# A change to a kernel

A Trainium2 kernel in raw Bass. Each change is traced through the code before it is run; then its result is given, and at the end why.

## The inputs

From the reference program:

~~~python
D_MODEL = 1024
BATCH = 1
SEQ = 512
DEPTH = 2
N_A = DEPTH // 2
N_B = DEPTH - N_A
HEAD_DIM = 64
MEM_LEN = 256
N_MEM_HEADS = 4
MEM_WIDTH = N_MEM_HEADS * HEAD_DIM
MIX_WIDTH = D_MODEL - MEM_WIDTH
CONV_CH = MIX_WIDTH
CONV_WIDTH = 31
N_FOX_HEADS = MIX_WIDTH // HEAD_DIM
D_FF = 2816
FFN_CONV_WIDTH = 3
BLOCK_Q = 128
RMS_EPS = 1e-6
LN_EPS = 1e-5
GRID_W = 64
CHUNK = 128
Q_BLOCK = 128
D_A = D_MODEL // 2
H_A = 8
HD_A = D_A // H_A
D_B = D_MODEL // 2
H_B = D_B // HEAD_DIM
KV_HEADS = 2
Q_PER_KV = H_B // KV_HEADS
D_KV = KV_HEADS * HEAD_DIM
ROPE_AXIS_DIM = HEAD_DIM // 2
ROPE_THETA = 10000.0
EPS = 1e-6
SPLITS = (D_A, D_A, D_A, D_B, D_KV, D_KV, D_B)
D_IN = sum(SPLITS)
D_MIX = D_A + D_B
_drawn_inputs = setup_inputs
def setup_inputs(seed=0):
    out = dict(first_inputs(seed))
    for name, value in second_inputs(seed + 1).items():
        if name != "x":
            out[name + "_2"] = value
    return out
def setup_inputs(seed=0):
    import zlib
    import numpy as np
    out = dict(_drawn_inputs(seed))
    spreads = {}
    factors = {'ln_b': 2.724, 'g_mem': 6.029, 'ln_a_b_2': 3.948, 'q_norm_g_2': 8.0, 'k_norm_g_2': 8.0}
    for name, (base, spread) in spreads.items():
        noise = np.random.default_rng([zlib.crc32(name.encode()), seed]).standard_normal(out[name].shape)
        drawn = base * np.exp(spread * noise) if base else spread * noise
        out[name] = __import__('jax').numpy.asarray(drawn.astype(out[name].dtype))
    for name, factor in factors.items():
        out[name] = (out[name] * factor).astype(out[name].dtype)
    return out
~~~

## The kernel

This version passes the check below. Parts that the changes do not touch are left out, as marked.

~~~python
from contextlib import ExitStack
import concourse.bass as bass
from concourse import mybir
P = 128
T = 512
TM = 256
D = 1024
KT = D // P
HD = 64
MIX = 768
MT = MIX // P
CW = 31
Q = 32
NQ = P // Q
PE_TAPS = (16, 16, 16, 16, 16, 24)
DVE_TAPS = tuple(CW - n for n in PE_TAPS)
ROOT_BITS = float(0x5F3759DF)
ROOT_SCALE = -1.0 / 8192
DFF = 2816
FT = DFF // P
QT = T // P
UNIT = KT * P
SLOTS = 4
LINE = 256
AHEAD = SLOTS - 1
N_FOX = 12
N_MEM = 4
N_GQA = 8
DA = 512
AT = DA // P
RMS_EPS = 1e-6
LN_EPS = 1e-5
EPS_2 = 1e-6
NEG = -1e30
UP_UNITS = 2 * FT
DOWN_PER_TILE = 3
DOWN_UNITS = DOWN_PER_TILE * KT
U_MEM0 = 0
U_QM0 = U_MEM0 + 4
U_GLU = U_QM0 + 2
U_MEM1 = U_GLU + 2 * MT
U_OUT0 = U_MEM1 + 4
U_UP0 = U_OUT0 + KT
U_DN0 = U_UP0 + UP_UNITS
U_B = U_DN0 + DOWN_UNITS
QM_UNIT, Q_UNIT, F_UNIT = 0, 2, 2 + MT
K_UNIT = (9, 10, 12, 14, 16, 18)
V_UNIT = (11, 13, 15, 17, 19, 20)
B_UNITS = F_UNIT + 1 + 2 * MT
U_OUT1 = U_B + B_UNITS
U_UP1 = U_OUT1 + KT
U_DN1 = U_UP1 + UP_UNITS
U_IN2 = U_DN1 + DOWN_UNITS
IN2_UNITS = DFF // P
ATT_FIRST = 9
STEP = 6
A_AT = [divmod(16 + 39 * i // 9, KT) for i in range(10)]
B_AT = [(3 + i, 4) for i in range(8)]
B_AT += [divmod(11 * KT + 40 * p // 3 + q, KT) for p in range(MT) for q in (0, 3, 6, 10)]
B_LATE = 7
L2_UNITS = IN2_UNITS + KT
UNITS = U_IN2 + 2 * L2_UNITS
def accs_before(u):
    n = u
    for first in (U_DN0, U_DN1):
        inside = min(max(u - first, 0), DOWN_UNITS)
        n -= inside - inside // DOWN_PER_TILE
    return n
PARAMS = {}
def _place_params():
    at = 0
    for name, n in (("g_mem", KT), ("g_mix0", KT), ("g_mix1", KT), ("b_glu", 2 * MT), ("w_dw_a", MT * CW),
                    ("b_dw_a", MT), ("ln_g", MT), ("ln_b", MT), ("g_kv", KT), ("b_f", 1), ("g_ffn0", KT),
                    ("g_ffn1", KT), ("w_dw_f0", 2 * FT * 3), ("w_dw_f1", 2 * FT * 3), ("b_dw_f0", 2 * FT),
                    ("b_dw_f1", 2 * FT), ("g_final", KT), ("pre_g0", KT), ("pre_g1", KT), ("post_g0", KT),
                    ("post_g1", KT), ("lna_g0", AT), ("lna_g1", AT), ("lna_b0", AT), ("lna_b1", AT),
                    ("qn0", 1), ("qn1", 1), ("kn0", 1), ("kn1", 1)):
        PARAMS[name] = at
        at += n
    return at
N_PARAMS = _place_params()
FIRST_PARAMS = 2 * KT
N_CONSTS = 4 * P + 2 + N_FOX + Q
class Tally:
    def __init__(self, sem, engine):
        self.sem, self.engine, self.n, self.at = sem, engine, 0, 0
    def did(self, ins):
        self.n += 1
        ins.then_inc(self.sem, 1)
        return ins
    def wait(self):
        self.engine.wait_ge(self.sem, self.at + self.n)
    def link(self, ins):
        self.did(ins)
        self.wait()
def two_blocks(nc, wstream, xT, memT, params, consts, rope, wsT, sbT, post_rows, out):
    f32, f32r, bf16 = mybir.dt.float32, mybir.dt.float32r, mybir.dt.bfloat16
    i32 = mybir.dt.int32
    ALU = mybir.AluOpType
    ACT = mybir.ActivationFunctionType
    AX = mybir.AxisListType
    MUL, ADD, SUB = ALU.mult, ALU.add, ALU.subtract
    ctx = ExitStack()
    with ctx:
        start = (nc.sbuf_base + 31) // 32 * 32
        cursor = [start]
        def put(name, shape, dt, at=None):
            size = 4 if dt != bf16 else 2
            for n in shape[1:]:
                size *= n
            size = (size + 31) // 32 * 32
            where = cursor[0] if at is None else at
            if at is None:
# ... lines 114 to 159 left out
        def region():
            at = [h0]
            def take(name, shape, dt=f32):
# ... lines 163 to 165 left out
                t = put(name, shape, dt, at[0])
                at[0] += (n + 31) // 32 * 32
                assert at[0] <= h0 + 2 * FT * T * 4
                return t
            take.at = lambda: at[0]
# ... lines 171 to 186 left out
        squares_at = take.at()
        glu = take("glu", [P, MT, T + CW - 1])
        conv = take("conv", [P, MT, T])
        x_sq = put("x_sq", [P, KT, T], f32, squares_at)
        mem_sq = put("mem_sq", [P, KT, TM], f32, squares_at + KT * T * 4)
        assert squares_at + KT * (T + TM) * 4 <= take.at()
        qm0 = take("qm0", [P, 2, T])
        mem_kv0 = take("mem_kv0", [P, 4, TM])
        vm0 = take("vm0", [P, 2, TM])
        pt0_at = take.at()
        pt0 = [take(f"pt0_{i}", [P, 2, T]) for i in range(2)]
        part = [put(f"part{i}", [P, T], f32, pt0_at + i * T * 4) for i in range(NQ)]
        sqm_sum = take("sqm_sum", [P, TM])
        rstd_m = take("rstd_m", [P, TM])
        gate = [take(f"gate{i}", [P, T]) for i in range(2)]
        diag = [take(f"diag{i}", [P, max(PE_TAPS), Q]) for i in range(2)]
        chain = [take(f"chain{i}", [P, T]) for i in range(2)]
        take = region()
        qf = take("qf", [P, MT, T])
        kf = take("kf", [P, MT, T])
        vst = [take(f"vst{i}", [P, T]) for i in range(2)]
        vf = take("vf", [P, QT, MIX])
        qm1 = take("qm1", [P, 2, T])
        vm1 = take("vm1", [P, 2, TM])
        pt1 = [[take(f"pt1_{n}_{i}", [P, QT, T]) for i in range(2)] for n in range(2)]
        fl = [take(f"fl{i}", [P, T]) for i in range(4)]
        gates = take("gates", [P, T], f32r)
        take = region()
        q_stack = [[put("q_stack10", [P, T], f32r, take.at())]]
        qk = take("qk", [P, 5, T])
        vch = take("vch", [P, T])
        vtok = take("vtok", [P, QT, P])
        va = take("va", [P, AT, T])
        ua = take("ua", [P, AT, T])
        q_stack.insert(0, [put(f"q_stack0{e}", [P, T], f32r, take.at() + e * T * 4) for e in range(2)])
        ga = take("ga", [P, 2, T])
        gb = take("gb", [P, AT, T])
        va_tok = take("va_tok", [P, QT, DA])
        sq_qk = take("sq_qk", [P, 5, T])
        sum_va, rstd_va, sq_va = sq_qk[:, 0, :], sq_qk[:, 1, :], [sq_qk[:, 2, :], sq_qk[:, 3, :]]
        ws_sb = take("ws_sb", [P, N_GQA, P])
        sb_sb = take("sb_sb", [P, AT, P])
        k_lo = put("k_lo", [P, 2, T], f32r, take.at())
        rope_sb = take("rope_sb", [P, 2, T])
        q_stack[1].append(put("q_stack11", [P, T], f32r, take.at()))
        roped = take("roped", [P, T])
        pt2 = [take(f"pt2_{i}", [P, QT, T]) for i in range(2)]
        def o_sb(m):
            return pt2[m // QT][:, m % QT, :]
        banks = ctx.enter_context(nc.psum_tensor("banks", [P, 8, T], f32))
        two_banks = [banks[:, 2 * i:2 * i + 2, :] for i in range(4)]
        bank = [two_banks[i // 2][:, i % 2, :] for i in range(8)]
        acc = bank[0:2]
        b_stat, b_cast = bank[2], bank[3]
        b_s = [bank[0], bank[1], bank[4], bank[5]]
        b_vt = [bank[6], bank[7]]
        b_rot = bank[2:4]
        b_mix = bank[7]
        b_turn = [bank[7], bank[6]]
# ... lines 246 to 251 stand in the diff
        TURNED_LAST = QT - 1 + KT - HEAD_BANKS + 1
        LAST_BANKS = (bank[2], bank[3], bank[5], bank[6], bank[7])
        def turned_head(k):
            return bank[2 + k % HEAD_BANKS][:, 0:HEAD]
        def turned_last(k):
            n = len(LAST_BANKS)
            return LAST_BANKS[k % n][:, k // n * P:k // n * P + P]
        b_first = bank[2:6]
        b_second = [bank[6], bank[7], bank[0], bank[1]]
        g_post = qk[:, 0:2, :]
        def x_tokens(q, c):
            return x[:, QT * c:QT * c + QT, q * P:(q + 1) * P]
        def w_rows(w, slot, half):
            return w[slot][:].rearrange("p k c -> p (k c)")[:, half * T:(half + 1) * T]
        def sem(name):
            return ctx.enter_context(nc.semaphore(name))
        consts_in = sem("consts_in")
        gains_in = sem("gains_in")
        params_in = sem("params_in")
        ln_squared = sem("ln_squared")
        first_squared = sem("first_squared")
        first_summed = sem("first_summed")
        ln_rows_up = sem("ln_rows_up")
        ln_rows_down = sem("ln_rows_down")
        x_in = [sem(f"x_in{i}") for i in range(4)]
        mem_in = [sem("mem_in0"), sem("mem_in1")]
        l2_in = sem("l2_in")
        unit_in = [sem(f"unit_in{s}") for s in range(SLOTS)]
        unit_hi = sem("unit_hi")
        unit_lo = sem("unit_lo")
        unit_used = sem("unit_used")
        acc_free = sem("acc_free")
        consts_b = sem("consts_b")
        g_in_ok = sem("g_in_ok")
        split_hi = sem("split_hi")
        split_lo = sem("split_lo")
        squared = sem("squared")
        sq_added = sem("sq_added")
        stat_up = sem("stat_up")
        stat_inv = sem("stat_inv")
        cast_up = sem("cast_up")
        cast_down = sem("cast_down")
        x_new = sem("x_new")
        sum_up = sem("sum_up")
        dve_did = sem("dve_did")
        act_did = sem("act_did")
        memsplit_hi = sem("memsplit_hi")
        memsplit_lo = sem("memsplit_lo")
        gate_ok = sem("gate_ok")
        glu_ok = sem("glu_ok")
        diag_ok = sem("diag_ok")
        part_up = sem("part_up")
        part_down = sem("part_down")
        fold_up = sem("fold_up")
        conv_down = sem("conv_down")
        s_sum = sem("s_sum")
        s_norm = sem("s_norm")
        s_act = sem("s_act")
        s_cent = sem("s_cent")
        vt_up = sem("vt_up")
        vt_down = sem("vt_down")
        at_s = sem("at_s")
        at_max = sem("at_max")
        at_exp = sem("at_exp")
        at_inv = sem("at_inv")
        at_p = sem("at_p")
        at_t = sem("at_t")
        at_pt_even = sem("at_pt_even")
        at_pt_odd = sem("at_pt_odd")
        at_o = sem("at_o")
        f_act = sem("f_act")
        f_done = sem("f_done")
        tap_mid = sem("tap_mid")
        tap0 = sem("tap0")
        taps = sem("taps")
        silu_g = sem("silu_g")
        h_mul = sem("h_mul")
        h_hi = sem("h_hi")
        h_lo = sem("h_lo")
        q_sq = sem("q_sq")
        q_gain = sem("q_gain")
        rot_up = sem("rot_up")
        rope_ok = sem("rope_ok")
        head_scale = sem("head_scale")
        qk_hi = sem("qk_hi")
        qk_lo = sem("qk_lo")
        ga_silu = sem("ga_silu")
        gb_silu = sem("gb_silu")
        tok_up = sem("tok_up")
        tok_down = sem("tok_down")
        z_up = sem("z_up")
        z_down = sem("z_down")
        ya_ok = sem("ya_ok")
        o_down = sem("o_down")
        yb_ok = sem("yb_ok")
        xs_free = sem("xs_free")
        out_done = sem("out_done")
        o_ready = sem("o_ready")
        ss_ok = sem("ss_ok")
        x_ss_ok = sem("x_ss_ok")
        turned = sem("turned")
        post_in = sem("post_in")
        xt_up = sem("xt_up")
        xt_down = sem("xt_down")
        class Attention:
            pass
        attentions = []
        def attention(name, heads, causal, q_of, k_of, v_of, pt, keys, gates, tile0, read, banks=tight):
            a = Attention()
            a.s, a.t, a.o = banks
            a.name, a.heads, a.causal, a.keys, a.gates, a.tile0 = name, heads, causal, keys, gates, tile0
            a.pts = pt
            a.q_of, a.k_of, a.v_of = q_of, k_of, v_of
            a.n = heads // 2 * QT
            a.i0 = sum(b.n for b in attentions)
            a.p0 = sum(b.heads // 2 for b in attentions)
            a.read, a.scale_rows, a.stacked = read, False, False
            attentions.append(a)
            return a
        def pt_of(a, p):
            return a.pts[(a.p0 + p) % len(a.pts)]
        def half(h):
            return slice(HD * (h % 2), HD * (h % 2) + HD)
        def mem_attention(name, qm, kv, vm, pt, read, banks=tight):
            return attention(
                name, N_MEM, False,
                lambda h, qt: qm[half(h), h // 2, qt * P:(qt + 1) * P],
                lambda h, nk: kv[half(h), h // 2, 0:nk],
# ... lines 380 to 386 stand in the diff
            lambda h, qt: qf[half(h), h // 2, qt * P:(qt + 1) * P],
            lambda h, nk: kf[half(h), h // 2, 0:nk],
            lambda h, kt: vf[:, kt, h * HD:(h + 1) * HD], pt1, T, gates, 0,
            lambda p: (o_down, 4 + p + 1) if p < MT - 2 else (split_lo, KT * SP_YF + 2 + p + 1), spaced)
        att_g = [attention(
            f"gqa{l}", N_GQA, False,
            lambda h, qt: qk[half(h), h // 2, qt * P:(qt + 1) * P],
            lambda h, nk: qk[half(h), 4, 0:nk],
            lambda h, kt: vtok[:, kt, HD * (h % 2):HD * (h % 2) + HD], [pt2], T, None, AT,
            lambda p, l=l: (yb_ok, AT * l + p + 1), spaced) for l in range(2)]
        for a in att_g:
            a.scale_rows = True
            a.stacked = True
        def keys_of(a, qt):
            return (qt + 1) * P if a.causal else a.keys
        def steps_in(j):
            first = KT * (j - ATT_FIRST)
            return [(STEP * s - first, s) for s in range(att_g[0].n + 2) if 0 <= STEP * s - first < KT]
        def b_block(i):
            return (att_m1, i) if i < att_m1.n else (att_f, i - att_m1.n)
        B_BLOCKS = att_m1.n + att_f.n
        def b_pair(i):
            p = (i - B_LATE) // QT
            if i < B_LATE or (i - B_LATE) % QT:
                return None
            return (att_m1, p) if p < 2 else (att_f, p - 2)
        def a_steps(j, k):
            return [i for i, at in enumerate(A_AT) if at == (j, k)]
        def b_steps(j, k):
            return [i for i, at in enumerate(B_AT) if at == (j, k)]
        def pair_ended(s):
            return (s - 5) // QT if s >= 5 and (s - 5) % QT == 0 else None
        NORMS = [("mem", KT, D, RMS_EPS), ("x", KT, D, RMS_EPS), ("ln", MT, MIX, LN_EPS), ("f0", KT, D, RMS_EPS),
                 ("b", KT, D, RMS_EPS), ("f1", KT, D, RMS_EPS), ("fin", 2 * KT, D, RMS_EPS)]
        for l in range(2):
            NORMS += [(f"pre{l}", 0, D, EPS_2), (f"ln{l}", AT, DA, EPS_2)]
        norm_at = {}
        count = 0
        for n, (name, tiles, _, _) in enumerate(NORMS):
            norm_at[name] = (n, count)
            count += tiles if name not in ("mem", "x", "ln") else 0
        STATS = ["mem", "x", "ln", "f0", "b", "f1", "fin", "pre0", "qk0", "ln0", "pre1", "qk1", "ln1"]
        stat_no = {name: i for i, name in enumerate(name for name in STATS if name != "pre0")}
        stat_no["pre0"] = stat_no["fin"]
        up_no = {name: i for i, name in enumerate(name for name in STATS if name not in ("pre0", "pre1"))}
        cast_no = {}
        count = 0
        for name in STATS:
            cast_no[name] = count
            count += 1
# ... lines 437 to 443 left out
        def _(sp):
# ... lines 445 to 480 left out
        def _(pool):
# ... lines 482 to 506 left out
            def diagonals(t):
                if t >= 2:
                    pool.wait_ge(part_up, NQ * (t - 1))
                n, w0 = PE_TAPS[t], PARAMS["w_dw_a"] + t * CW + DVE_TAPS[t]
# ... lines 511 to 524 left out
            for j in range(2 * MT):
                low((U_GLU + j + AHEAD) % SLOTS, U_GLU + j + AHEAD)
                for k in range(KT):
                    for i in a_steps(j, k):
                        if i < att_m0.n:
                            scale_block(att_m0, i)
# ... lines 531 to 539 left out
            for l in range(2):
                u0 = U_IN2 + l * L2_UNITS
                for j in range(ATT_FIRST, IN2_UNITS):
                    low((u0 + j + AHEAD) % SLOTS, u0 + j + AHEAD)
                    for _, i in steps_in(j):
# ... lines 545 to 548 left out
        def _(act):
            A = nc.scalar.activation
            own = Tally(act_did, act)
# ... lines 552 to 691 left out
            def mem_values_down(t):
                act.wait_ge(vt_up, VT_M0 + 2)
                values_down(VT_M0 + t, vm0[:, :, t * P:(t + 1) * P],
# ... lines 695 to 704 left out
            for j in range(2 * MT):
# ... lines 706 to 709 left out
                if j == 2:
                    exponentials(att_m0, 0)
# ... lines 712 to 715 left out
                for k in range(KT):
                    for i in a_steps(j, k):
                        if 0 < i < att_m0.n:
                            exponentials(att_m0, i)
                        if 1 <= i <= att_m0.n:
                            odd_down(att_m0, i - 1)
            gate_sigmoid(MT - 1)
            high_for(U_MEM1)
            for p in range(2):
                tile_free(XF_A, U_MEM1 - 1, p)
                act.wait_ge(o_down, p + 1)
                A(xs_hi[:, p, :], qm0[:, p, :], ACT.Copy).then_inc(split_hi, 1)
# ... lines 728 to 732 left out
            for t in range(MT):
                act.wait_ge(s_cent, t + 1)
                A(glu[:, t, 0:T], conv[:, t, :], ACT.Square).then_inc(ln_squared, 1)
# ... lines 736 to 739 left out
            for t in range(MT):
# ... lines 741 to 744 left out
                own.link(A(conv[:, t, :], conv[:, t, :], ACT.Silu, scale=col("ln_g", t), bias=col("ln_b", t)))
                if t == 0:
                    act.wait_ge(unit_used, U_MEM1)
                A(xs_hi[:, 2 + t, :], conv[:, t, :], ACT.Copy).then_inc(split_hi, 1)
# ... lines 749 to 753 left out
            def y_high(k):
                tile_free(XF_KV, U_B + B_UNITS - 1, k)
                act.wait_ge(o_down, 2 + k + 1)
# ... lines 757 to 800 left out
            for l in range(2):
# ... lines 802 to 863 left out
                for j in range(3, IN2_UNITS):
# ... lines 865 to 878 left out
                    for n, (_, i) in enumerate(steps_in(j)):
# ... lines 880 to 957 left out
        def _(dve):
            V = nc.vector
            own = Tally(dve_did, dve)
# ... lines 961 to 980 left out
            def add_square(name, k):
# ... lines 982 to 989 left out
                else:
                    dve.wait_ge(sq_added, base + last + 1)
                    V.tensor_tensor(sums[:], sums[:], src, ADD).then_inc(sq_added, 1)
            def invert(name):
# ... lines 994 to 996 left out
                else:
                    w = QT
                    _, _, channels, eps = NORMS[norm_at[name][0]]
# ... lines 1000 to 1014 left out
                own.link(V.tensor_scalar(m, sums, 1.0 / channels, eps, MUL, ADD))
                if name == "fin":
                    own.link(V.tensor_scalar(r[:, 0:QT], m[:, 0:QT], EPS_2, None, MUL))
                    own.link(V.scalar_tensor_tensor(out=m[:, QT:w], in0=sums[:, QT:w], scalar=1.0 / channels,
                                                    in1=r[:, 0:QT], op0=MUL, op1=ADD))
                own.link(V.tensor_scalar(t.bitcast(i32), m.bitcast(i32), 1, None, ALU.arith_shift_right))
                own.link(V.tensor_scalar(r.bitcast(i32), t.bitcast(i32), -1.0, ROOT_BITS, MUL, ADD))
                for step in range(3):
                    own.link(V.tensor_tensor(t, m, r, MUL))
                    own.link(V.scalar_tensor_tensor(out=t, in0=t, scalar=-0.5, in1=r, op0=MUL, op1=MUL))
                    ins = V.scalar_tensor_tensor(out=r, in0=t, scalar=1.5, in1=r, op0=ADD, op1=MUL)
                    if step < 2:
                        own.link(ins)
# ... lines 1028 to 1039 left out
            def residual(first, name, no, gain):
                for m in range(KT):
# ... lines 1042 to 1048 left out
                    V.tensor_tensor(x[:, m, :], x[:, m, :], src[:], ADD).then_inc(acc_free, 1)
# ... lines 1050 to 1065 left out
            def maxima(a, i):
# ... lines 1067 to 1073 left out
                if a.scale_rows:
                    own.link(V.tensor_reduce(nraw[:], scores_of, AX.X, ALU.max, negate=True))
# ... lines 1076 to 1103 left out
            def ffn(l, up, dn, name):
# ... lines 1105 to 1107 left out
                own.link(V.memset(u_g[:, 0:2], 0.0))
                V.memset(u_v[:, 0:2], 0.0).then_inc(h_lo, 1)
                dve.wait_ge(h_lo, pairs0 + l + 1)
                def pair_down(g, j, banks):
# ... lines 1112 to 1116 left out
                    for e, (src, dst) in enumerate(((u_g, t_g), (u_v, t_v))):
                        ch = pair + e * FT
                        dve.wait_ge(tap0, n * 2 + (e + 1))
                        V.scalar_tensor_tensor(out=dst[:], in0=src[:, 1:1 + T],
                                               scalar=par[:, bass.ds(ch * 3 + (w0 + 1), 1)], in1=dst[:],
                                               op0=MUL, op1=ADD).then_inc(tap_mid, 1)
                        dve.wait_ge(tap_mid, n * 2 + (e + 1))
                        V.scalar_tensor_tensor(out=dst[:], in0=src[:, 0:T],
                                               scalar=par[:, bass.ds(ch * 3 + w0, 1)], in1=dst[:],
                                               op0=MUL, op1=ADD).then_inc(taps, 1)
# ... lines 1127 to 1138 left out
                for m in range(KT):
                    dve.wait_ge(unit_used, dn + (m + 1) * DOWN_PER_TILE)
                    V.tensor_tensor(x[:, m, :], x[:, m, :], acc[(accs_before(dn) + m) % 2][:],
                                    ADD).then_inc(acc_free, 1)
# ... lines 1143 to 1151 left out
            def layer_norm(name, base, src, n, total=b_vt[1], copies=1):
                dve.wait_ge(sum_up, base[0] + 1)
                for t in range(n):
                    V.scalar_tensor_tensor(out=src[:, t, :], in0=total[:], scalar=-1.0 / (n * P * copies), in1=src[:, t, :],
                                           op0=MUL, op1=ADD).then_inc(s_cent, 1)
            def weight_low(u):
                dve.wait_ge(unit_hi, u + 1)
                dve.wait_ge(unit_lo, u)
                V.tensor_tensor(w_lo[u % SLOTS][:].rearrange("p k c -> p (k c)"), raw[u % SLOTS][:],
                                w_hi[u % SLOTS][:].rearrange("p k c -> p (k c)").bitcast(f32),
                                SUB).then_inc(unit_lo, 1)
            def mem_down(dst, j, first, src):
                dve.wait_ge(unit_used, first + j // 2 * 2 + 2)
                V.tensor_tensor(dst[:, j, :], src[:, j % 2 * TM:j % 2 * TM + TM], rstd_m[:], MUL).then_inc(acc_free, 1)
            dve.wait_ge(gains_in, 16)
            for k in range(KT):
                dve.wait_ge(memsplit_hi, k + 1)
                V.scalar_tensor_tensor(out=mem_lo[:, k, :], in0=memx[:, k, :], scalar=col("g_mem", k),
                                       in1=mem_hi[:, k, :].bitcast(f32), op0=MUL, op1=SUB).then_inc(memsplit_lo, 1)
            weight_low(1)
            weight_low(2)
            dve.wait_ge(first_squared, KT)
            V.tensor_reduce(sqm_sum[:], mem_sq[:].rearrange("p k t -> p t k"), AX.X, ADD).then_inc(first_summed, 1)
            for k in range(KT):
                dve.wait_ge(split_hi, KT * SP_A + k + 1)
                V.scalar_tensor_tensor(out=xs_lo[:, k, :], in0=x[:, k, :], scalar=col("g_mix0", k),
                                       in1=xs_hi[:, k, :].bitcast(f32), op0=MUL, op1=SUB).then_inc(split_lo, 1)
            weight_low(5)
            invert("mem")
            dve.wait_ge(first_squared, 2 * KT)
            V.tensor_reduce(sq_sum[:], x_sq[:].rearrange("p k t -> p t k"), AX.X, ADD).then_inc(first_summed, 1)
            spread("mem", rstd_m, TM)
            for j in range(4):
                mem_down(mem_kv0, j, U_MEM0, bank[4 + j // 2])
            invert("x")
            spread("x", rstd)
            for j in range(2):
                scaled(qm0[:, j, :], U_QM0 + j, factor=HD ** -0.5, bank=bank[2 + j])
            dve.wait_ge(params_in, 16)
            V.tensor_tensor(g_in[:], par[:, PARAMS["g_final"]:PARAMS["g_final"] + KT],
                            par[:, PARAMS["pre_g0"]:PARAMS["pre_g0"] + KT], MUL).then_inc(g_in_ok, 1)
            dve.wait_ge(first_summed, 2)
            for t in range(MT):
                own.did(V.memset(glu[:, t, 0:CW - 1], 0.0))
            def conv_finish(t):
                dve.wait_ge(fold_up, NQ * (t + 1))
                own.wait()
                V.scalar_tensor_tensor(out=conv[:, t, :], in0=b_fold[:], scalar=col("b_dw_a", t), in1=conv[:, t, :],
                                       op0=ADD, op1=ADD).then_inc(conv_down, 1)
            def glu_product(t):
                dve.wait_ge(gate_ok, t + 1)
                V.scalar_tensor_tensor(out=glu[:, t, CW - 1:], in0=glu[:, t, CW - 1:], scalar=col("b_glu", t),
                                       in1=gate[t % 2][:], op0=ADD, op1=MUL).then_inc(glu_ok, 1)
# ... lines 1205 to 1218 stand in the diff
            def mem_out_down(p):
                dve.wait_ge(at_o, 2 * p + 2)
                V.tensor_copy(qm0[:, p, :], att_m0.o[0][:]).then_inc(o_down, 1)
            for j in range(2 * MT):
                t = j // 2 - 1
                ahead = a_steps(j, 0) + a_steps(j, 1) if j in (2, 4) else []
                for i in ahead:
                    maxima(att_m0, i)
                    if i == 0:
                        inverses(att_m0, 0)
                if j >= 2 and j % 2 == 0:
                    own.wait()
                    glu_product(t)
                for k in range(KT):
                    at = KT * (j % 2) + k
                    for i in a_steps(j, k):
                        if i < att_m0.n and i not in ahead:
                            maxima(att_m0, i)
                        if 1 <= i <= att_m0.n:
                            even_down(att_m0, i - 1)
                        if 0 < i < att_m0.n:
                            inverses(att_m0, i)
                        p = pair_ended(i)
                        if p is not None:
                            mem_out_down(p)
                    if t >= 0:
                        conv_taps(t, at, at + 1)
                if 8 <= j < 12:
                    conv_finish(j - 8)
                scaled(glu[:, j // 2, CW - 1:] if j % 2 == 0 else gate[j // 2 % 2][:], U_GLU + j,
                       bank=bank[6] if j == 2 else None)
            glu_product(MT - 1)
            own.wait()
            conv_taps(MT - 1, 0, 5)
            conv_finish(MT - 2)
            conv_taps(MT - 1, 5, DVE_TAPS[MT - 1])
            conv_finish(MT - 1)
            layer_norm("ln", (0,), conv, MT, bank[2], Q)
            for p in range(2):
                dve.wait_ge(split_hi, KT * SP_YA + p + 1)
                V.tensor_tensor(xs_lo[:, p, :], qm0[:, p, :], xs_hi[:, p, :].bitcast(f32), SUB).then_inc(split_lo, 1)
            for j in range(4):
                mem_down(mem_kv1, j, U_MEM1, acc[j // 2])
            invert("ln")
            dve.wait_ge(cast_up, cast_no["ln"] + 1)
            for t in range(MT + 2):
                if t < MT:
                    ins = V.tensor_tensor(conv[:, t, :], conv[:, t, :], cast_bank("ln")[:], MUL)
                    ins.then_inc(s_norm if t < MT - 1 else cast_down, 1)
                if t >= 2:
                    dve.wait_ge(split_hi, KT * SP_YA + t + 1)
                    V.tensor_tensor(xs_lo[:, t, :], conv[:, t - 2, :], xs_hi[:, t, :].bitcast(f32),
                                    SUB).then_inc(split_lo, 1)
            residual(U_OUT0, "f0", SP_F0, "g_ffn0")
            invert("f0")
            spread("f0", rstd)
            ffn(0, U_UP0, U_DN0, "b")
            invert("b")
            spread("b", rstd)
            def kv_low(k):
                dve.wait_ge(split_hi, KT * SP_KV + k + 1)
                V.scalar_tensor_tensor(out=xs_lo[:, k, :], in0=x[:, k, :], scalar=col("g_kv", k),
                                       in1=xs_hi[:, k, :].bitcast(f32), op0=MUL, op1=SUB).then_inc(split_lo, 1)
            def gate_logs():
                dve.wait_ge(f_act, 3)
                own.link(V.tensor_scalar(fl[2][:], fl[0][:], col("b_f"), 0.0, ADD, ALU.min))
                own.link(V.tensor_tensor(fl[0][:], fl[1][:], fl[2][:], SUB))
                own.link(V.memset(fl[2][:], 1.0))
            def gate_sums():
                own.link(V.tensor_tensor_scan(fl[3][:], fl[2][:], fl[0][:], 0.0, MUL, ADD))
                own.link(V.tensor_copy(gates[:], fl[3][:]))
                for low in (slice(P // 4, P // 2), slice(3 * P // 4, P)):
                    V.tensor_tensor(gates[low, :], fl[3][low, :], gates[low, :].bitcast(f32), SUB).then_inc(f_done, 1)
            def out_down(a, p):
                dve.wait_ge(at_o, 2 * (a.p0 + p) + 2)
                dst = qm1[:, p, :] if a is att_m1 else qf[:, p, :]
                V.tensor_copy(dst, a.o[0][:]).then_inc(o_down, 1)
            def y_low(k):
                dve.wait_ge(split_hi, KT * SP_YF + k + 1)
                src = qm1[:, k, :] if k < 2 else qf[:, k - 2, :] if k < KT - 2 else att_f.o[0][:]
# ... lines 1299 to 1344 left out
            def final_norm():
                dve.wait_ge(cast_up, cast_no["pre0"] + 1)
                for k in range(KT):
                    ins = V.scalar_tensor_tensor(out=x[:, k, :], in0=x[:, k, :], scalar=col("g_final", k),
                                                 in1=cast_bank("pre0")[:], op0=MUL, op1=MUL)
                ins.then_inc(cast_down, 1)
            for l in range(2):
# ... lines 1352 to 1359 left out
                def rope(t):
# ... lines 1361 to 1365 left out
                    own.link(V.tensor_tensor(roped[:], b_rot[t % 2][:], rope_sb[:, 1, :], MUL))
                    own.link(V.tensor_tensor(qk[:, t, :], qk[:, t, :], rope_sb[:, 0, :], MUL))
                    V.tensor_tensor(qk[:, t, :], qk[:, t, :], roped[:], ADD).then_inc(rope_ok, 1)
# ... lines 1369 to 1383 left out
                def va_sum(t):
                    dve.wait_ge(acc_free, a0 + 6 + t + 1)
                    if t == 1:
                        own.did(V.tensor_tensor(sum_va[:], va[:, 0, :], va[:, 1, :], ADD))
                        return
                    own.wait()
                    ins = V.tensor_tensor(sum_va[:], sum_va[:], va[:, t, :], ADD)
                    if t == AT - 1:
                        ins.then_inc(s_sum, 1)
                    else:
                        own.did(ins)
                def centred(t):
                    if t == 0:
                        dve.wait_ge(sum_up, 1 + l + 1)
                    V.scalar_tensor_tensor(out=va[:, t, :], in0=b_mix[:], scalar=-1.0 / DA, in1=va[:, t, :],
                                           op0=MUL, op1=ADD).then_inc(s_cent, 1)
# ... lines 1400 to 1403 left out
                def mixed(t):
                    dve.wait_ge(z_up, AT * l + t + 1)
                    z = b_mix[:].rearrange("p (c i) -> p c i", i=P)
                    own.link(V.tensor_tensor(z, z, sb_sb[:, t:t + 1, :].to_broadcast([P, QT, P]), ADD))
# ... lines 1408 to 1415 left out
                for j in range(IN2_UNITS):
# ... lines 1417 to 1424 left out
                    for n, (_, i) in enumerate(steps_in(j)):
# ... lines 1426 to 1493 left out
                def row_root(q):
# ... lines 1495 to 1497 left out
                    own.link(V.tensor_scalar(m, ss[:, n:n + 1], ss[:, n + QT:n + QT + 1], 1.0 / D, ADD, MUL))
                    own.link(V.tensor_scalar(m, m, EPS_2, None, ADD))
                    own.link(V.tensor_scalar(t.bitcast(i32), m.bitcast(i32), 1, None, ALU.arith_shift_right))
                    own.link(V.tensor_scalar(r.bitcast(i32), t.bitcast(i32), -1.0, ROOT_BITS, MUL, ADD))
                    for three in (-3.0, -12.0, -768.0):
                        own.link(V.tensor_scalar(t, m, r, r, MUL, MUL))
                        own.link(V.tensor_scalar(r, t, three, r, ADD, MUL))
                    return r
                def add_rows(q):
                    r = row_root(q)
                    for c in range(2):
                        now = x_tokens(q, c)
                        add = o_sb(2 * q + c)
                        done = now if l == 0 else add.rearrange("p (k t) -> p k t", t=P)
                        V.scalar_tensor_tensor(out=done, in0=add.rearrange("p (k t) -> p k t", t=P), scalar=r, in1=now,
                                               op0=MUL, op1=ADD).then_inc(x_new, 1)
# ... lines 1514 to 1530 left out
        def _(pe):
# ... lines 1532 to 1536 left out
            def unit(u, a, hi=xs_hi, lo=xs_lo, width=T, first=None, hook=None, g=0, first_sem=None, lead=0,
# ... lines 1538 to 1543 left out
                for k in range(KT):
                    for at, step in before:
                        if at == k:
# ... lines 1547 to 1555 left out
            def two_units(u, a, first, before=()):
                for e in range(2):
                    pe.wait_ge(unit_lo, u + e + 1)
                for k in range(KT):
                    for at, step in before:
                        if at == k:
# ... lines 1562 to 1612 left out
            def part_unit(u, dst, first, columns, end, before=()):
                for k in range(KT):
                    for at, step in before:
                        if at == k:
# ... lines 1617 to 1639 left out
            def enter_first(u, a):
                unit(u, a, first=KT * SP_C0, hook={KT - 1: lambda: stat("fin")})
                unit(u + 1, a + 1, hook={KT - 1: lambda: cast("fin", at=QT)})
                unit(u + 2, a + 2, hook={3: lambda: cast("pre0")}, wait_acc=False, dst=b_s[2])
            def stat(name, src=sq_sum, tiles=QT):
                if name in ("mem", "x"):
                    pe.wait_ge(first_summed, 1 if name == "mem" else 2)
                else:
                    _, base = norm_at[name]
                    count = NORMS[norm_at[name][0]][1]
                    pe.wait_ge(sq_added, base + count)
# ... lines 1651 to 1660 left out
            def cast(name, tiles=QT, at=0):
# ... lines 1662 to 1665 left out
                for q in range(tiles):
                    last = nc.tensor.transpose(cast_bank(name)[:, q * P:(q + 1) * P],
                                               small[:, at + q:at + q + 1].to_broadcast([P, P]), ident)
# ... lines 1669 to 1710 left out
            def output(a, p):
                n = a.p0 + p
                pe.wait_ge(at_pt_even, a.i0 + QT * (p + 1))
                pe.wait_ge(at_pt_odd, a.i0 + QT * (p + 1))
                n1 = n - len(a.o)
                if n1 >= 0:
                    b = [c for c in attentions if c.p0 <= n1][-1]
                    s, v = b.read(n1 - b.p0)
                    pe.wait_ge(s, v)
                nt = a.keys // P
                for k in range(nt):
                    q0 = k * P if a.causal else 0
                    for e in range(2):
                        last = MM(a.o[n % len(a.o)][half(e), q0:T], a.v_of(2 * p + e, k), pt_of(a, p)[e][:, k, q0:T],
                                  start=(k == 0), stop=(k == nt - 1))
                        if k == nt - 1:
                            last.then_inc(at_o, 1)
            def attend(a):
                scores(a, 0)
                scores(a, 1)
                for i in range(a.n):
                    if i + 2 < a.n:
                        scores(a, i + 2)
                    transposes(a, i)
                    if i and i % QT == 0:
                        output(a, i // QT - 1)
                output(a, a.heads // 2 - 1)
            def ffn(l, up, dn, name, no):
                a0 = accs_before(up)
                unit(up, a0, first=KT * no, hook={KT - 1: lambda: stat(name)})
                unit(up + 1, a0 + 1, hook={KT - 1: lambda: cast(name)})
                unit(up + 2, a0 + 2, wait_acc=False, dst=bank[4])
                unit(up + 3, a0 + 3, wait_acc=False, dst=bank[5])
                with pe.Fori(1, UP_UNITS // 4) as g:
                    for j in range(4):
                        unit(up + j, a0 + j, g=g)
                a0 = accs_before(dn)
                with pe.Fori(0, 2) as g:
                    for m in range(4):
                        pe.wait_ge(acc_free, g * 4 + (a0 + m - 1))
                        for c in range(DOWN_PER_TILE):
                            u = dn + m * DOWN_PER_TILE + c
                            if m == 0:
                                pe.wait_ge(h_lo, l * (FT + 1) + 1 + min(FT, (c + 1) * KT))
                            pe.wait_ge(unit_lo, g * (4 * DOWN_PER_TILE) + (u + 1))
                            for k in range(KT):
                                t = c * KT + k
                                if t < FT:
                                    last = products(acc[(a0 + m) % 2][:], u % SLOTS, k, hid_hi[:, t, :],
                                                    hid_lo[:, t, :], t == 0, t == FT - 1)
                            last.then_inc(unit_used, 1)
            def conv_parts(t):
                pe.wait_ge(glu_ok, max(t + 1, 3))
                pe.wait_ge(diag_ok, t + 1)
                if t:
                    pe.wait_ge(part_down, NQ * t)
                for g in range(PE_TAPS[t] // NQ):
                    for j in range(NQ):
                        tap = g * NQ + j
                        for i in range(NQ):
                            rows = slice(Q * i, Q * (i + 1))
                            last = MM(b_part[i][Q * j:Q * (j + 1), :], diag[t % 2][rows, tap, :],
                                      glu[rows, t, DVE_TAPS[t] + tap:DVE_TAPS[t] + tap + T], start=g == 0,
                                      stop=g == PE_TAPS[t] // NQ - 1)
                            if tap == PE_TAPS[t] - 1:
                                last.then_inc(part_up, 1)
            def conv_fold(t):
                pe.wait_ge(part_down, NQ * (t + 1))
                if t:
                    pe.wait_ge(conv_down, t)
                for i in range(NQ):
                    MM(b_fold[Q * i:Q * (i + 1), :], fold, part[i][:], start=True, stop=True).then_inc(fold_up, 1)
            def mem_unit(u, dst, first=None, before=()):
                pe.wait_ge(unit_lo, u + 1)
                for k in range(KT):
                    for at, step in before:
                        if at == k:
                            step()
                    if first is not None:
                        pe.wait_ge(memsplit_lo, k + 1)
                    last = products(dst, u % SLOTS, k, mem_hi[:, k, :], mem_lo[:, k, :], k == 0, k == KT - 1)
                last.then_inc(unit_used, 1)
            def half_bank(b, j):
                return b[:, j % 2 * TM:j % 2 * TM + TM]
            def a_step(i):
                if i < att_m0.n:
                    if i == 0:
                        pe.wait_ge(acc_free, U_GLU)
                    scores(att_m0, i)
                p = pair_ended(i)
                if p is not None:
                    output(att_m0, p)
                if i == 1:
                    pe.wait_ge(vt_down, VT_M0 + 2)
                if 1 <= i <= att_m0.n:
                    transposes(att_m0, i - 1)
            def ln_rows(dst, src, tiles):
                for t in tiles:
                    rows = slice(Q * (t % NQ), Q * (t % NQ) + Q)
                    last = MM(dst[rows, :], ones[:, 0:Q], src(t), start=t < NQ, stop=t + NQ >= MT)
                return last
            def ln_sums(first, end):
                pe.wait_ge(conv_down, end)
                return ln_rows(bank[2], lambda t: conv[:, t, :], range(first, end))
            def ln_total():
                pe.wait_ge(ln_rows_down, 1)
# ... lines 1817 to 1836 left out
            def mem_values_up(t):
                pe.wait_ge(acc_free, U_QM0)
                values_up(VT_M0 + t, mem_kv0[:, 2 + t, :], 2)
# ... lines 1840 to 1847 left out
            for j in range(2 * MT):
# ... lines 1849 to 1860 left out
                if j == 6:
                    pe.wait_ge(at_pt_even, att_m0.n)
                    pe.wait_ge(at_pt_odd, att_m0.n)
                    pe.wait_ge(o_down, 2)
# ... lines 1865 to 1931 left out
            for l in range(2):
# ... lines 1933 to 2017 left out
                for j in range(3, IN2_UNITS):
                    before = [(k, lambda i=i: attention_step(i)) for k, i in steps_in(j)] + HEADS_AT.get(j, [])
# ... lines 2020 to 2164 left out
~~~

## The check

Each version is built for the chip and then run in the instruction-level simulator with its race detector on. The run must end, and the outputs must be finite and agree with the reference within bounds. A version can fail by a data race, a semaphore race, a deadlock, NaN or inf, wrong values, a read of memory that it has not written, or a refusal by the build. The simulator fills memory that was never written with NaN and refuses most reads of bytes that still belong to an earlier tile.

## Change 1, to the kernel above

~~~diff
--- before.py
+++ after.py
@@ -246,6 +246,7 @@
         b_key = bank[5]
         tight = ([two_banks[0], two_banks[2]], bank[6:8], bank[2:4])
         spaced = ([two_banks[1]], bank[4:6], bank[6:7])
+        one_bank = ([bank[2].rearrange("p (e k) -> p e k", e=2)], bank[4:6], bank[6:7])
         b_part, b_fold = bank[4:8], bank[3]
         HEAD = (QT - 1) * P
         HEAD_BANKS = 6
@@ -380,7 +381,7 @@
                 lambda h, kt: vm[:, kt, h * HD:(h + 1) * HD], pt, TM, None, MT, read, banks)
         (SP_A, SP_YA, SP_F0, SP_Q, SP_KV, SP_YF, SP_F1, SP_C0, SP_YC0, SP_C1, SP_C1_LAST, SP_YC1) = range(12)
         XF_A, XF_O0, XF_Q, XF_KV, XF_O1, XF_C = range(6)
-        att_m0 = mem_attention("m0", qm0, mem_kv0, vm0, [pt0], lambda p: (o_down, p + 1), spaced)
+        att_m0 = mem_attention("m0", qm0, mem_kv0, vm0, [pt0], lambda p: (o_down, p + 1), one_bank)
         att_m1 = mem_attention("m1", qm1, mem_kv1, vm1, pt1, lambda p: (o_down, 2 + p + 1), spaced)
         att_f = attention(
             "fox", N_FOX, True,
@@ -1205,14 +1206,17 @@
                 dve.wait_ge(glu_ok, t + 1)
             def conv_taps(t, first, end):
                 even = {0: bank[7], 1: bank[7], 3: bank[2], 4: bank[2]}.get(t, chain[0])
+                odd = bank[3] if t < 2 else chain[1]
+                last_odd = (DVE_TAPS[t] - 2) // 2 * 2 + 1
                 for tap in range(first, min(end, DVE_TAPS[t])):
-                    c = (even, chain[1])[tap % 2][:]
+                    c = (even, odd)[tap % 2][:]
                     window, weight = glu[:, t, tap:tap + T], col("w_dw_a", t * CW + tap)
                     if tap < 2:
                         own.did(V.tensor_scalar(c, window, weight, None, MUL))
                     else:
                         dve.wait_ge(dve_did, own.n - 1)
-                        own.did(V.scalar_tensor_tensor(out=c, in0=window, scalar=weight, in1=c, op0=MUL, op1=ADD))
+                        done = chain[1][:] if tap == last_odd else c
+                        own.did(V.scalar_tensor_tensor(out=done, in0=window, scalar=weight, in1=c, op0=MUL, op1=ADD))
                     if tap == DVE_TAPS[t] - 1:
                         own.wait()
                         own.link(V.tensor_tensor(conv[:, t, :], even[:], chain[1][:], ADD))
~~~

### Trace

1. Hunks.
- Hunk 1 adds `one_bank`: the scores view is `bank[2]` as [128, 2, 256]; `bank[4:6]` and `bank[6:7]` stay as in `spaced`.
- Hunk 2 gives `att_m0` `one_bank`, so its scores move from banks 2 and 3 to bank 2 alone.
- Hunk 3a adds `odd` (`bank[3]` for t < 2, else `chain[1]`) and `last_odd`.
- Hunk 3b sends tap `last_odd` to `chain[1]` through `done`.

2. Shape. Each head has TM = 256 keys, and 2 × 256 × 4 B = 2048 B is one bank. Head e takes columns 256e to 256e+255. The size fits.

3. Tap arithmetic. `DVE_TAPS` = (15, 15, 15, 15, 15, 7). For 15, `last_odd` = 13 // 2 × 2 + 1 = 13; for 7, it is 5 // 2 × 2 + 1 = 5. For t = 0, tap 1 writes bank 3 with `tensor_scalar`, so VectorE writes it before any read. Taps 3 to 11 accumulate there. Tap 13 reads bank 3 and writes `chain[1]`. Tap 14 does `own.wait()` and adds `even` and `chain[1]`. For t ≥ 2, `done` equals `c`. The sum is unchanged.

4. Operand legality. `in0=window` is SBUF, `in1=c` is the single PSUM tensor input, the scalar is a pointer, and writes are fp32. The closing add reads `even` (PSUM) and `chain[1]` (SBUF). The Trainium skill page "PSUM — Partial Sum Buffer" permits one PSUM tensor input per VectorE instruction, which is met.

5. VectorE neighbours. `dve.wait_ge(dve_did, own.n - 1)` at tap n covers tap n−2 at least. Tap 13's write of `chain[1]` for t = 1 follows the linked add of t = 0. Tap 1 of t = 1 overwrites bank 3 after tap 13 of t = 0, which `own.wait()` at tap 14 covers.

6. Other users of bank 3. Taps for t = 0 run in j = 2, 3 and for t = 1 in j = 4, 5. Before them, `scaled(qm0[:, 1, :], ..., bank=bank[3])` reads it on VectorE; `scaled` is left out, and `glu_product` with its waits lies between. `b_cast` is bank 3; the body of `spread("x")`, which runs earlier still, is left out too. Afterwards `conv_fold(0)` writes `b_fold` = bank 3 behind `part_down`, which follows `conv_parts(0)` and its `pe.wait_ge(glu_ok, max(t + 1, 3))`. The third `glu_ok` comes from `glu_product(2)` at j = 6, directly after `own.wait()`, which covers all taps of t = 1. That line closes the fold hazard.

7. Schedule of scores. `A_AT[i]` = divmod(16 + 39i // 9, 8) gives 16, 20, 24, 29, 33, 37, 42, 46, 50, 55: (2,0), (2,4), (3,0), (3,5), (4,1), (4,5), (5,2), (5,6), (6,2), (6,7). With `att_m0.n` = 4 // 2 × 4 = 8, scores run for i = 0 to 7 during j = 2 to 5. None of them touches bank 3 any more. Bank 2 becomes `even` for t = 3 at j = 8, unchanged by the diff.

8. Do the two score matmuls of a block collide in bank 2? The operands are printed: `qm[half(h), h // 2, qt * P:(qt + 1) * P]` and `kv[half(h), h // 2, 0:nk]`, with `half(h)` = `slice(HD * (h % 2), HD * (h % 2) + HD)`. For i = 0, head 0 reads partitions 0 to 63 and head 1 reads 64 to 127. The Trainium skill page "TensorE: Matmul & The Clock Gate" says the row tile follows the operands' start partition and that matmuls in distinct row groups run concurrently. These are row tiles 0 and 64. Both outputs have 128 query rows, hence partitions 0 to 127. Under `spaced`, e = 0 and e = 1 land in banks 2 and 3. Now both land in bank 2, on all four quadrants. The PSUM page cited in step 4 states that different row tiles cannot access one bank together, that software must synchronise them, and that disjoint columns do not avoid a collision. `stacked` is False for `att_m0`. The body of `scores` is left out; `a_step` calls `scores(att_m0, i)` once per block, and its only printed wait, `pe.wait_ge(acc_free, U_GLU)`, stands before the call. No printed line separates the two heads, and the diff adds no wait.

9. Remaining effects in bank 2. A `start` on head 1 clears the written bits, not head 0's data; `gates` is None for this attention, so no printed operand accumulates afterwards. VectorE `maxima` and ScalarE `exponentials` now share one bank across both heads. Semaphores `at_max` and `at_exp` exist, but the bodies are left out, so a per-head overlap is neither shown nor excluded.

10. Weighing. The bank 3 chain, the riskiest new VectorE access, is legal, written before read, and closed against the fold by `pe.wait_ge(glu_ok, max(t + 1, 3))`. No semaphore count changes, so neither a semaphore race nor a deadlock is indicated. First in rank is step 8: two matmuls from row tiles 0 and 64 writing bank 2 with no printed ordering, present on every schedule from block i = 0 at (j, k) = (2, 0). The overlap in step 9 is only possible and comes later. The forecast is a PSUM bank conflict, reported as a data race.

Verdict before the run: it fails with a data race (chance of passing: 25 in 100).

### Result

The version failed with a data race.

~~~text
PsumBankConflict: PSUM bank conflict (core 0): PE WRITE(banks) and the earlier PE WRITE(banks) both use PSUM bank 2, partitions 0-31, and nothing orders them: the earlier instruction is PE instruction #209 and engine PE is only synchronized with PE instructions through #199. PSUM collision: two Tensor Engine matmuls from different row tiles (stationary operands at SBUF partitions 0 and 64, tiling mode 64x128) write the same PSUM bank quadrant (partitions 0-127 and 0-127) without ordering. The PE array runs different row tiles of one tiling mode concurrently; on trn2 this is NRT error 1004 (PSUM_COLLISION) at 4 or more fp32 columns per matmul and silently wrong sums at 1-2 columns.
Prior Instruction I-5601 :  PE Matmult wait:S[acc_free]>=6 out=[dt.float32@banks_set+1024:[[4096, 128], [1, 256]]] in=[dt.float32@mem_kv0_106_set:[[1024, 64], [1, 256]], dt.float32@qm0_105_set:[[1024, 64], [1, 128]]] start_tensor_calc=True stop_tensor_calc=True tile_size=(64, 128) tile_position=(0, 0)  update:S[at_s]++1
Current Instruction I-5602 :  PE Matmult out=[dt.float32@banks_set+1280:[[4096, 128], [1, 256]]] in=[dt.float32@mem_kv0_106_set+65536:[[1024, 64], [1, 256]], dt.float32@qm0_105_set+65536:[[1024, 64], [1, 128]]] start_tensor_calc=True stop_tensor_calc=True tile_size=(64, 128) tile_position=(64, 0)  update:S[at_s]++1
~~~

## Trying a fix

Step 8 found this fault: the matmuls on `qm0` and `mem_kv0` at partitions 0 and 64 both write bank 2, at +1024 and +1280. A repair can make head 1 wait for head 0's `at_s` increment, and the next block's head 0 for head 1's, keeping `one_bank`.

~~~diff
--- before.py
+++ after.py
@@ -1797,4 +1797,11 @@
             def half_bank(b, j):
                 return b[:, j % 2 * TM:j % 2 * TM + TM]
+            m0_query = att_m0.q_of
+            def m0_query_in_order(h, qt):
+                written = 2 * (h // 2 * QT + qt) + h % 2
+                if written:
+                    pe.wait_ge(at_s, written)
+                return m0_query(h, qt)
+            att_m0.q_of = m0_query_in_order
             def a_step(i):
                 if i < att_m0.n:
~~~

Each score matmul raises `at_s` by one, so waiting for 2i before head 0 and 2i + 1 before head 1 orders all writes of bank 2. The left-out `scores` likely asks for each head's query just before its matmul; if it asks for both first, the wait deadlocks. The other risk is step 9: VectorE and ScalarE reading different heads of bank 2 together. Passing is more likely than either. Chance of passing: 69 in 100.

The patched version passed the check.

The pass confirms that the wait between the two heads orders their writes of bank 2, with `one_bank` and the bank 3 chain kept; the patched version was not run on a chip. It cures the fault and gives up the overlap of the two heads' matmuls. Where the wait lands rested on the left-out `scores`, and the run shows no deadlock. The even heads' wait was not tested alone, so its need is not proven. The waits order the score writes of `att_m0` among themselves, not all writes of bank 2 as the try says: `conv_taps` for t = 3 and 4 and `ln_sums` write that bank too, and the patch adds no wait for them.

## Why change 1 failed

The rule is in the message and in the Trainium skill page "PSUM — Partial Sum Buffer": different row tiles may not use one bank at once, and software must order them. Before the change the two matmuls were protected by `spaced`, whose `two_banks[1]` covers banks 2 and 3, likely one per head (`scores` is left out). A chip would be harmed: message and page both give error 1004 from 4 fp32 columns per matmul, and these write 256 (not run on a chip).

The trace in hindsight. Step 8 decided it. One clause of it is false: `pe.wait_ge(acc_free, U_GLU)` is not the only printed wait of `a_step`, which also has `pe.wait_ge(vt_down, VT_M0 + 2)` at `i == 1`. That wait stands after the call of `scores`, so it does not separate the two heads and the conclusion holds. Step 8 rested on the left-out `scores`; the message settles that doubt, since the second matmul carries no wait, and its offset fits the column split of step 2. Step 6 rested partly on the left-out `scaled` and `spread`. The failing run stopped at the first score pair; the patched version ran to its end with the bank 3 chain in place and passed. It also keeps both heads in bank 2, and the check reported no VectorE and ScalarE overlap of the kind step 9 left open.

To carry over. When a change packs two matmul outputs into one PSUM bank, compare the start partitions of their operands. If they fall in different row tiles of one tiling mode and the outputs share a quadrant, disjoint columns do not help: a wait or an explicit drain between them, or separate banks, is needed.
